# A change to a kernel

A Trainium2 kernel in raw Bass. Each change is traced through the code before it is run; then its result is given, and at the end why.

## The inputs

From the reference program:

~~~python
D_MODEL = 1024
BATCH = 1
SEQ = 256
DEPTH = 2
N_MIXERS = 2
HEAD_DIM = 64
MEM_LEN = 256
MEM_HEADS = 4
MIX_HEADS = D_MODEL // HEAD_DIM - MEM_HEADS
SWA_Q_HEADS = MIX_HEADS
SWA_KV_HEADS = MIX_HEADS // 4
WINDOW = 128
BLOCK = 128
DIFF_HEADS = MIX_HEADS // 2
DIFF_V_DIM = 2 * HEAD_DIM
N_EXPERTS = 64
TOP_K = 8
N_GROUPS = 8
TOPK_GROUPS = 4
EXPERT_HIDDEN = D_MODEL // 4
SHARED_HIDDEN = D_MODEL // 4
ROUTED_SCALE = 2.5
MOE_BLOCK = 256
DN_ALPHA = (2.0 * DEPTH) ** 0.25
DN_BETA = (8.0 * DEPTH) ** -0.25
LN_EPS = 1e-5
NEG = -1e30
kernel_name = 'hybrid_swa_sink_diffattn_memxattn_moe_deepnorm'
_drawn_inputs = setup_inputs
def setup_inputs(seed: int = 0) -> dict:
    key = jax.random.key(seed)
    ks = jax.random.split(key, 24)
    D = D_MODEL
    n_a = (DEPTH + 1) // 2
    n_b = DEPTH // 2
    sd = D ** -0.5
    nrm = lambda k, shape, scale: jax.random.normal(k, shape, jnp.float32) * scale
    qa, kva = SWA_Q_HEADS * HEAD_DIM, SWA_KV_HEADS * HEAD_DIM
    qb, vb = DIFF_HEADS * 2 * HEAD_DIM, DIFF_HEADS * DIFF_V_DIM
    mq = MEM_HEADS * HEAD_DIM
    w_in_a = jnp.concatenate([nrm(ks[0], (n_a, D, qa + kva), sd),
                              nrm(ks[1], (n_a, D, kva), sd * DN_BETA),
                              nrm(ks[2], (n_a, D, mq), sd)], axis=-1)
    w_in_b = jnp.concatenate([nrm(ks[3], (n_b, D, 2 * qb), sd),
                              nrm(ks[4], (n_b, D, vb), sd * DN_BETA),
                              nrm(ks[5], (n_b, D, mq), sd)], axis=-1)
    w_mem_kv = jnp.concatenate([nrm(ks[6], (DEPTH, D, mq), sd),
                                nrm(ks[7], (DEPTH, D, mq), sd * DN_BETA)], axis=-1)
    return {
        'x': nrm(ks[8], (BATCH, SEQ, D), 1.0),
        'mem': nrm(ks[9], (BATCH, MEM_LEN, D), 1.0),
        'w_in_a': w_in_a,
        'sinks': nrm(ks[10], (n_a, SWA_Q_HEADS), 0.5),
        'w_in_b': w_in_b,
        'lambda_qk': nrm(ks[11], (n_b, 4, HEAD_DIM), 0.1),
        'subln_g': 1.0 + nrm(ks[12], (n_b, DIFF_V_DIM), 0.02),
        'w_mem_kv': w_mem_kv,
        'w_out': nrm(ks[13], (DEPTH, D, D), sd * DN_BETA),
        'ln_g': 1.0 + nrm(ks[14], (DEPTH, 2, D), 0.02),
        'ln_b': nrm(ks[15], (DEPTH, 2, D), 0.02),
        'w_router': nrm(ks[16], (DEPTH, D, N_EXPERTS), sd),
        'router_bias': nrm(ks[17], (DEPTH, N_EXPERTS), 0.01),
        'w_gate': nrm(ks[18], (DEPTH, N_EXPERTS, D, EXPERT_HIDDEN), sd),
        'w_up': nrm(ks[19], (DEPTH, N_EXPERTS, D, EXPERT_HIDDEN), sd),
        'w_down': nrm(ks[20], (DEPTH, N_EXPERTS, EXPERT_HIDDEN, D), EXPERT_HIDDEN ** -0.5 * DN_BETA),
        'w_shared_gate': nrm(ks[21], (DEPTH, D, SHARED_HIDDEN), sd),
        'w_shared_up': nrm(ks[22], (DEPTH, D, SHARED_HIDDEN), sd),
        'w_shared_down': nrm(ks[23], (DEPTH, SHARED_HIDDEN, D), SHARED_HIDDEN ** -0.5 * DN_BETA),
    }
def setup_inputs(seed=0):
    import zlib
    import numpy as np
    out = dict(_drawn_inputs(seed))
    spreads = {}
    factors = {'sinks': 2.99, 'subln_g': 3.894}
    for name, (base, spread) in spreads.items():
        noise = np.random.default_rng([zlib.crc32(name.encode()), seed]).standard_normal(out[name].shape)
        drawn = base * np.exp(spread * noise) if base else spread * noise
        out[name] = __import__('jax').numpy.asarray(drawn.astype(out[name].dtype))
    for name, factor in factors.items():
        out[name] = (out[name] * factor).astype(out[name].dtype)
    return out
~~~

## The kernel

This version passes the check below. Parts that the changes do not touch are left out, as marked.

~~~python
import math
from contextlib import ExitStack
import numpy as np
import concourse.bass as bass
from concourse import mybir
F32 = mybir.dt.float32
BF16 = mybir.dt.bfloat16
F32R = mybir.dt.float32r
I32 = mybir.dt.int32
ALU = mybir.AluOpType
ACT = mybir.ActivationFunctionType
AX_X = mybir.AxisListType.X
P = 128
D = 1024
# ... lines 15 to 17 left out
DEPTH = 2
# ... lines 19 to 22 left out
NE = 64
NGROUP = 8
PER_GROUP = NE // NGROUP
TOPK_GROUPS = 4
HID = D // 4
# ... lines 28 to 31 left out
WINDOW = 128
KV_COLS = 2 * KV_HEADS * HD
KT = D // P
TT = SEQ // P
FT = HID // P
SLOTS = 64
TILE_SLOTS = SLOTS // TT
NO_SLOT = 1.0e6
RING = 4
PAIRS = NE // 2
UNROLL = RING // 2
MATRIX = KT * HID
REGION = 6
# ... lines 45 to 50 stand in the diff
RES_OCTET = RES_PAIR // OCT_PAIRS
HEADS_EARLY, HEADS_LATE = slice(0, 10), slice(10, 12)
MASKED = -1.0e32
BIG = 1.0e30
NBUF = 4
BATCH = 4
# ... lines 57 to 66 left out
def build_trunk(nc, x_in, xT_in, memT_in, w_in_a, sinks, w_in_b, lambda_qk, subln_g, w_mem_kv, w_out, ln_g, ln_b,
# ... lines 68 to 111 left out
    with ExitStack() as ctx:
        def sb(name, shape, dt=F32):
            return ctx.enter_context(nc.sbuf_tensor(name, shape, dt))
        named = {}
        def sem(name):
            if name not in named:
                named[name] = ctx.enter_context(nc.semaphore(name))
            return named[name]
# ... lines 120 to 126 left out
        work_at = nc.sbuf_base
# ... lines 128 to 130 left out
        def over(name, shape, at, dt=F32):
            return nc.alloc_sbuf_tensor_at(name, shape, dt, offset=at)
# ... lines 133 to 139 left out
        heads = over("heads", [P, TT, 768], xhalf_at + 8192)
        xg = work[:, 0:4096].rearrange("p (k s) -> p k s", k=KT)
# ... lines 142 to 152 stand in the diff
        scratch = acc[:].rearrange("p t n -> p (t n)")
        score = [scratch[:, i * 257:(i + 1) * 257] for i in range(NBUF)]
        prob = [scratch[:, 1028 + i * 257:1028 + (i + 1) * 257] for i in range(3)] + [work[:, 8192:8449]]
        soft = [over(f"soft{i}", [P, 256], xhalf_at + 1024 * i) for i in range(3)] + [work[:, 8450:8706]]
# ... lines 157 to 161 left out
        ident_bf = sb("ident_bf", [P, P], BF16)
        ones = sb("ones", [P, P], BF16)
# ... lines 164 to 170 stand in the diff
        slots_in_tile = slot_no[:].rearrange("p (t s) -> p t s", s=TILE_SLOTS)
        lower = sb("lower", [P, NGROUP, NGROUP])
        sinkrow = sb("sinkrow", [P, MIX_HEADS])
        biasrow = sb("biasrow", [P, DEPTH, NE])
        lamrow = over("lamrow", [P, 4, HD], xhalf_at + 6144)
        sublnrow = over("sublnrow", [P, 2 * HD], xhalf_at + 7168)
        lamv = sb("lamv", [P, 8])
# ... lines 178 to 189 left out
        hsT = route[:].rearrange("p (f i) t e -> p f (i t e)", f=FT)
        top2 = sb("top2", [P, TT, NGROUP, 8])
        gsc = sb("gsc", [P, TT, NGROUP])
# ... lines 193 to 206 stand in the diff
        cmax = sb("cmax", [P, 1])
# ... lines 208 to 210 left out
        banks = [ctx.enter_context(nc.psum_tensor(f"bank{i}", [P, 512], F32)) for i in range(8)]
        yb = banks[0:2]
        sums = banks[4:8]
        up_bank, gate_bank = banks[2], banks[3]
        gather_bank = (0, 1, 2, 0, 1, 2, 0, 2)
        first_gather_bank = (0, 2, 1, 3, 0, 1, 2, 0)
        yend_bank = (yb[1][:, 0:256], gate_bank[:, 0:256])
# ... lines 218 to 224 left out
        def item_loads(it):
            l, name = it
            at = place_of[it]
# ... lines 228 to 248 left out
        def matrices(first, n=1):
# ... lines 250 to 320 left out
        def by_column(row):
            return row.rearrange("p (m k) -> p k m", k=KT)
        def by_chunk(row):
# ... lines 324 to 330 stand in the diff
        def _(sp):
# ... lines 332 to 335 left out
            def load_part(it, part):
                dst, src = item_loads(it)[part]
                sp.dma_start(dst, src).then_inc(sem(f"landed_{it[1]}_{part}"), 16)
# ... lines 339 to 393 left out
            def last_up(l, units):
                sp.wait_ge(sem(f"hidden_{l}"), units)
                dst = matrices(matrix_at(1, 0, 1), 2).rearrange("p (e k n) -> p e k n", e=2, k=KT)
                src = w_up[l, PAIRS - 1].rearrange("p e (k n) -> p e k n", k=KT)
                for half in range(2):
                    ks = slice(half * KT // 2, (half + 1) * KT // 2)
                    sp.dma_start(dst[:, :, ks, :], src[:, :, ks, :]).then_inc(sem(f"up_landed{UNROLL + half}_{l}"), 16)
# ... lines 401 to 408 stand in the diff
                sp.sem_inc(sem(f"up_landed0_{l}"), 16)
                expert(l, 1, 0, 1)
            def load_up_apart(l):
                sp.dma_start(up_apart, by_k(w_up[l, 0, :, 0, :])).then_inc(sem(f"up_apart_{l}"), 16)
# ... lines 413 to 415 left out
            rows = [[(biasrow[:], router_bias.rearrange("(o a) b -> o a b", o=1).broadcast_to([P, DEPTH, NE])),
# ... lines 417 to 421 left out
            def load_rows(l):
                for dst, src in rows[l]:
                    sp.dma_start(dst, src).then_inc(sem("rows"), 16)
            def load_norm(n, extra):
                sp.wait_ge(sem(f"hidden_{n // 2}"), extra * PAIRS + (RES_PAIR + 1))
# ... lines 427 to 431 left out
            for l in range(DEPTH):
                for it in pre[l]:
                    if it[1] in before_it[l]:
                        used(sp, (l, before_it[l][it[1]]))
                    elif l > 0:
                        of_pair = 0 if place_of[it] >= REGION else 1
                        sp.wait_ge(sem(f"down_done_{l - 1}"), extra * NE + (NE - RING + 2 * of_pair + 2))
# ... lines 439 to 448 left out
                    if it == (0, "out0"):
                        load_rows(0)
                        for i, w in enumerate((ln_g, ln_b)):
                            sp.dma_start(lnrow[:, i, :], w[0, 0:1, :].broadcast_to([P, D])).then_inc(sem("lnrow0"), 16)
                        load_x()
                        pair(0, 0, 0, 2)
                    if it == (1, "in2"):
# ... lines 456 to 462 stand in the diff
                        for e in range(2):
# ... lines 464 to 540 left out
                with sp.If(extra > 0):
                    with sp.Fori(0, extra) as r:
# ... lines 543 to 546 left out
                            sp.sem_inc(sem(f"down_rest{e}_{l}"), 16)
# ... lines 548 to 553 stand in the diff
                            reload_down(l, before + UNROLL * i, i - 1, 1)
# ... lines 555 to 568 left out
            def store(t, cols):
                sp.dma_start(out[0, t * P:(t + 1) * P, cols], x[:, t, cols]).then_inc(sem("out"), 16)
# ... lines 571 to 579 left out
        def _(pool):
            made = sem("const")
            n = 0
            def step(ins):
                nonlocal n
                n += 1
                ins.then_inc(made, 1)
                pool.wait_ge(made, n)
            step(pool.memset(ident[:], 0.0))
            step(pool.affine_select(out=ident[:], in_=ident[:], compare_op=ALU.not_equal, fill=1.0, base=0,
                                    pattern=[[-1, P]], channel_multiplier=1))
            step(pool.tensor_copy(ident_bf[:], ident[:]))
            step(pool.memset(ones[:], 1.0))
            step(pool.affine_select(out=before[:], in_=ones[:], compare_op=ALU.is_gt, fill=0.0, base=0,
                                    pattern=[[1, P]], channel_multiplier=-1))
# ... lines 595 to 598 left out
            step(pool.affine_select(out=negdist[:], in_=negdist[:], compare_op=ALU.is_ge, fill=MASKED, base=P,
                                    pattern=[[-1, 2 * P]], channel_multiplier=1))
            step(pool.affine_select(out=negdist[:], in_=negdist[:], compare_op=ALU.is_ge, fill=MASKED,
                                    base=WINDOW - 1 - P, pattern=[[1, 2 * P]], channel_multiplier=-1))
# ... lines 603 to 612 stand in the diff
            step(pool.memset(eps[:], LN_EPS))
            assert n == CONSTS
            for l in range(DEPTH):
                base = 0 if l == 0 else len(jobs[0])
# ... lines 617 to 659 left out
        def _(pe):
# ... lines 661 to 675 left out
            def product(dst, pairs):
                for n, (a, b) in enumerate(pairs):
                    last = pe.matmul(dst, a, b, start=(n == 0), stop=(n == len(pairs) - 1))
                return last
# ... lines 680 to 683 left out
            for l in range(DEPTH):
# ... lines 685 to 872 left out
                        pe.wait_ge(sem("turned"), pbase + first_product(l, j))
# ... lines 874 to 883 left out
                    pe.wait_ge(sem("turned"), m0 + len(pair))
# ... lines 885 to 979 left out
                pe.wait_ge(sem("rows"), ROWS[l] * 16)
# ... lines 981 to 996 left out
                pe.wait_ge(sem("const"), CONSTS)
# ... lines 998 to 1003 left out
                product(bank[:, TT * NE:2 * TT * NE], [(ones[:], both)]).then_inc(sem("group"), 1)
# ... lines 1005 to 1007 left out
                def s_(name):
# ... lines 1009 to 1015 stand in the diff
                        if earlier:
                            chunk_out(O, earlier[-1])
                        if backs is None and k == 0:
                            pe.wait_ge(sem(f"shared_silu_{l}"), TT)
# ... lines 1020 to 1026 stand in the diff
                        for t in range(TT):
# ... lines 1028 to 1044 stand in the diff
                    b = j % 2
                    pe.wait_ge(s_(f"gate_landed{2 * b}"), rs * 16 + 16)
# ... lines 1047 to 1061 left out
                def up(U, j, rs, kept, r, place, by_halves=False):
                    b = j % 2
                    pe.wait_ge(s_("hT_ready"), U + 1)
                    pe.wait_ge(s_(f"up_landed{2 * b}"), rs * 16 + 16)
                    if not by_halves:
                        pe.wait_ge(s_(f"up_landed{2 * b + 1}"), rs * 16 + 16)
                    for e in range(2):
                        if kept:
                            pe.wait_ge(s_(f"kept_1{e}"), 16)
                    w = [up_view(b, e) for e in range(2)]
# ... lines 1072 to 1078 stand in the diff
                            pe.wait_ge(s_(f"up_landed{2 * b + 1}"), rs * 16 + 16)
                        for e in range(2):
                            last = pe.matmul(up_bank[slots_of(e), 0:HID], xg[:, k, slots_of(2 * j + e)], w[e][:, k, :],
                                             start=(k == 0), stop=(k == KT - 1))
                    last.then_inc(s_("hidden"), 1)
                def turn_h(U):
                    pe.wait_ge(s_("h_ready"), U + 1)
# ... lines 1086 to 1097 stand in the diff
                            w.append(resident_view(2, e))
                        else:
                            w.append(down_view(b, e))
                    pe.wait_ge(s_("hT_ready"), U + 2)
                    for half in range(2):
                        if half == 0:
                            pe.wait_ge(s_("xg_act"), 4 * gathers + 1)
                        else:
                            pe.wait_ge(s_("xg_dve"), 4 * gathers + 1)
                            pe.wait_ge(s_("back_ready"), turned + 1)
                            pe.wait_ge(s_("gcol_ready"), turned + 1)
# ... lines 1109 to 1126 stand in the diff
                    for e in range(2):
                        pe.wait_ge(s_(f"down_landed{2 * b + e}"), r * (STEPS * 16) + STEPS * 16)
                        w.append(down_view(b, e))
                    pe.wait_ge(s_("hT_ready"), U + 2)
                    for part, (dst, cols) in enumerate([(yb[0][:], slice(0, 512)), (yend_bank[0], slice(512, 768)),
# ... lines 1132 to 1134 left out
                                pe.wait_ge(s_(f"down_rest{e}"), r * 16 + 16)
# ... lines 1136 to 1171 stand in the diff
                    for q in ((), (0,), (1, 2), (3,))[shared or 0]:
# ... lines 1173 to 1189 stand in the diff
                    for j in range(OCT_PAIRS):
                        unit(r, RES_OCTET, j, shared=j, kept=(j == 0), kept_before=(j == 1))
                    with pe.Fori(RES_OCTET + 1, OCTETS - 1) as o:
                        for j in range(OCT_PAIRS):
                            unit(r, o, j)
# ... lines 1195 to 1201 stand in the diff
                    scatter_end(1).then_inc(s_("rounded"), 1)
                for n in (2, 0, 3, 1):
# ... lines 1204 to 1209 stand in the diff
            src = bank_at(G[0, f"k{n}"])
# ... lines 1211 to 1218 left out
        def _(act):
# ... lines 1220 to 1223 left out
            def copy(dst, src):
                return act.activation(dst, src, ACT.Copy)
            def scaled(dst, src):
                return act.activation(dst, src, ACT.Copy, scale=SCALE)
            for it, part in (((0, "in1"), 0), ((0, "in1"), 1), ((0, "in0"), 0), ((0, "in0"), 1)):
                dst, src = item_loads(it)[part]
# ... lines 1230 to 1233 left out
            for l in range(DEPTH):
# ... lines 1235 to 1290 left out
                        .then_inc(sem("turned"), 1)
# ... lines 1292 to 1342 left out
                act.activation(rsc[:], bank_of(g, TT, NE), ACT.Exp, scale=-1.0).then_inc(read, 1)
# ... lines 1344 to 1346 left out
                def shared_out(t, r):
                    act.wait_ge(sem(f"shared_turned_{l}"), r * TT + (t + 1))
                    copy(hsT[:, :, t * P:(t + 1) * P], shared_hT.rearrange("p (f s) -> p f s", f=FT)).then_inc(sem(f"shared_hT_{l}"), 1)
                def s_(name):
                    return sem(f"{name}_{l}")
                def silu(U):
                    act.wait_ge(s_("gated"), U + 1)
                    act.activation(sg, gate_bank[:, 0:HID], ACT.Silu).then_inc(s_("silu"), 1)
# ... lines 1355 to 1396 stand in the diff
                act.sem_inc(s_("shared_hT"), 1)
                act.wait_ge(s_("routed"), 1)
# ... lines 1399 to 1407 stand in the diff
                    for j in range(OCT_PAIRS):
                        unit(r, RES_OCTET, j, shared=j)
# ... lines 1410 to 1416 left out
                act.activation(passed, x[:, 1, :], ACT.Copy, scale=-1.0 / D, accum_out=mv[:, 1, 0:1]).then_inc(sem("mean_less"), 1)
                norm_std(2 * l + 1, 0)
                act.wait_ge(sem("mean_less"), l + 1)
                act.activation(passed, x[:, 1, :], ACT.Square, bias=mv[:, 1, 0:1], accum_out=mv[:, 1, 1:2]).then_inc(sem("stats"), 1)
                act.wait_ge(sem("stats"), TT * (2 * l + 1) + 2)
                act.activation(std[:, 1, :], mv[:, 1, 1:2], ACT.Sqrt, scale=1.0 / D, bias=eps[:]).then_inc(sem("std"), 1)
        @block.vector
        def _(dve):
# ... lines 1425 to 1431 left out
            def copy(dst, src):
                return dve.tensor_copy(dst, src)
# ... lines 1434 to 1455 left out
            for l in range(DEPTH):
# ... lines 1457 to 1492 left out
                    dve.wait_ge(sem("rows"), ROWS[1] * 16)
# ... lines 1494 to 1591 left out
                dve.wait_ge(sem("rows"), ROWS[l] * 16)
# ... lines 1593 to 1628 left out
                def s_(name):
                    return sem(f"{name}_{l}")
                def equal(dst, slots, e, n, r):
                    dve.wait_ge(s_("slots_set"), r + 1)
                    shape = [P, TT, n, slots.shape[-1]]
# ... lines 1634 to 1642 stand in the diff
                dve.wait_ge(sem("chosen"), l + 1)
                shared_hidden(0)
                g = G[l, "rank"]
# ... lines 1646 to 1668 left out
                dve.tensor_tensor(gp[2], gate[:], gp[1], ALU.subtract).then_inc(s_("gates_set"), 1)
                one_hot(0, 0, 0, 0)
                def gathered(O, bank_of_chunk=gather_bank):
# ... lines 1672 to 1730 stand in the diff
                    last_octet = True
                    for j in range(OCT_PAIRS):
                        unit(r, OCTETS - 1, j, last=(j == OCT_PAIRS - 1))
# ... lines 1734 to 1777 left out
~~~

## The check

Each version is built for the chip and then run in the instruction-level simulator with its race detector on. The run must end, and the outputs must be finite and agree with the reference within bounds. A version can fail by a data race, a semaphore race, a deadlock, NaN or inf, wrong values, a read of memory that it has not written, or a refusal by the build. The simulator fills memory that was never written with NaN and refuses most reads of bytes that still belong to an earlier tile.

## Change 1, to the kernel above

~~~diff
--- before.py
+++ after.py
@@ -45,6 +45,8 @@
 STEPS = PAIRS // UNROLL
 OCTET = 8
 OCT_PAIRS = OCTET // 2
+QUAD = 4
+QUADS = NE // QUAD
 OCTETS = NE // OCTET
 RES_PAIR = 16
 RES_STEP = RES_PAIR // UNROLL
@@ -142,11 +144,10 @@
         hidrow = work[:, 4096:4352]
         hT = [work[:, c:c + 256].rearrange("p (f s) -> p f s", f=FT) for c in (4352, 4864)]
         sg = work[:, 4608:4864]
-        yhalf = over("yhalf", [P, 2, D], work_at + 4 * 5120, F32R)
         yend = [work[:, 5120 + c:5120 + c + 256] for c in (512, 768)]
         hot8 = over("hot8", [P, TT, OCTET * TILE_SLOTS], work_at + 4 * 7168, F32R)
-        back = [over(f"back{i}", [P, P], work_at + 4 * (8192 + P * i), F32R) for i in range(OCT_PAIRS)]
-        hot_tile = [over(f"hot_tile{i}", [P, TT, 2 * TILE_SLOTS], work_at + 4 * (8704 + 64 * i), BF16) for i in range(2)]
+        back = [over(f"back{i}", [P, TT, P], work_at + 4 * (8192 + TT * P * i), F32R) for i in range(OCT_PAIRS // 2)]
+        hot_tile = [over(f"hot_tile{i}", [P, TT, QUAD * TILE_SLOTS], work_at + 4 * (8704 + P * i), BF16) for i in range(2)]
         sgs = work[:, 3584:4096].rearrange("p (t n) -> p t n", t=TT)
         hsrow = work[:, 7680:8192].rearrange("p (t n) -> p t n", t=TT)
         shared_wd = acc[:]
@@ -164,7 +165,9 @@
         zeros = sb("zeros", [P, 512], BF16)
         before = sb("before", [P, P], BF16)
         negdist = over("negdist", [P, 2 * P], xhalf_at + 3072)
+        apart_at = nc.sbuf_base
         apart = sb("apart", [P, FT, D])
+        yhalf = [over(f"yhalf{t}", [P, 2, D], at, F32R) for t, at in enumerate((work_at + 4 * 5120, apart_at))]
         up_apart = work[:, 5120:7168].rearrange("p (k n) -> p k n", k=KT)
         iota0 = sb("iota0", [P, TT * TILE_SLOTS])
         slot_no = sb("slot_no", [P, TT * TILE_SLOTS])
@@ -193,14 +196,15 @@
         cmp1 = sb("cmp1", [P, TT, NGROUP, NGROUP])
         cmp2 = sb("cmp2", [P, TT, NGROUP, NGROUP])
         grank = sb("grank", [P, TT, NGROUP])
-        gmask = sb("gmask", [P, TT, NGROUP])
+        gmask = gsc
         goff = sb("goff", [P, TT, NGROUP])
         top8 = sb("top8", [P, TT, 8])
         chosen = sb("chosen", [P, TT, NE], BF16)
         gparts = sb("gparts", [P, TT, NE, 3], BF16)
         gcol = sb("gcol", [P, OCT_PAIRS])
-        own_block = sb("own_block", [P, 2 * TT, 3])
-        slot_parts = sb("slot_parts", [P, 2 * TT, 3])
+        own_block = sb("own_block", [P, TT, QUAD, 3])
+        slot_parts = cmp1[:].rearrange("p t g h -> p t (g h)")[:, :, 0:QUAD * 3]
+        gend = lamv[:, 5:6]
         gsum = sb("gsum", [P, TT])
         grec = sb("grec", [P, TT])
         rank = sb("rank", [P, TT, NE])
@@ -324,7 +328,7 @@
             return row.rearrange("p (k m) -> p k m", k=KT)
         block = ctx.enter_context(nc.Block())
         IDENT = 2
-        CONSTS = 15
+        CONSTS = 19
         ROWS = (2, 5)
         WARM = 9
         @block.sync
@@ -401,8 +405,9 @@
             def reload(l, units, i, b, kept=False):
                 reload_gate(l, units, i, b, kept)
                 reload_up(l, units, i, b, kept)
-            def next_down(l):
-                sp.dma_start(apart[:], w_down[l, 1, :, 1, :].rearrange("p (f n) -> p f n", f=FT)).then_inc(sem("down_apart"), 16)
+            def load_down_apart(l):
+                sp.dma_start(apart[:], w_down[l, 1, :, 1, :].rearrange("p (f n) -> p f n", f=FT)).then_inc(sem(f"up_apart_{l}"), 16)
+            def next_down_rest(l):
                 sp.sem_inc(sem(f"down_landed{RING - 1}_{l}"), 16)
                 expert(l, 1, RING - 1, 2)
             def next_up(l):
@@ -456,7 +461,8 @@
                         used(sp, (1, "in3"))
                         next_up(1)
                     if it == (l, ("shared", "out1")[l]):
-                        next_down(l)
+                        load_down_apart(l)
+                        next_down_rest(l)
                     if it == (l, ("out1", "shared")[l]):
                         expert(l, 0, 2, 1)
                     if it[1] == ("out0", "in2")[l]:
@@ -548,6 +554,7 @@
                         reload(l, before + 2, 0, 1)
                         reload_down(l, before + 1, 0, 0)
                         sp.wait_ge(sem(f"rounded_{l}"), r + 1)
+                        load_down_apart(l)
                         load_up_apart(l)
                         with sp.Fori(1, RES_STEP) as i:
                             reload(l, before + UNROLL * i + 1, i, 0)
@@ -603,10 +610,13 @@
             step(pool.iota(iota0[:], pattern=[[0, TT], [1, TILE_SLOTS]], base=1,
                            channel_multiplier=0, allow_small_or_imprecise_dtypes=True))
             step(pool.memset(own_block[:], 1.0))
-            step(pool.affine_select(out=own_block[:], in_=own_block[:], compare_op=ALU.is_ge, fill=0.0, base=0,
-                                    pattern=[[-TILE_SLOTS, 2 * TT], [0, 3]], channel_multiplier=1))
-            step(pool.affine_select(out=own_block[:], in_=own_block[:], compare_op=ALU.is_ge, fill=0.0, base=TILE_SLOTS - 1,
-                                    pattern=[[TILE_SLOTS, 2 * TT], [0, 3]], channel_multiplier=-1))
+            for first, block in ((0, own_block[:, 0]), (QUAD // 2, own_block[:, 1, 0:2]), (0, own_block[:, 1, 2:4])):
+                wide = block.shape[1]
+                row = first * TILE_SLOTS
+                step(pool.affine_select(out=block, in_=block, compare_op=ALU.is_ge, fill=0.0, base=-row,
+                                        pattern=[[-TILE_SLOTS, wide], [0, 3]], channel_multiplier=1))
+                step(pool.affine_select(out=block, in_=block, compare_op=ALU.is_ge, fill=0.0, base=row + TILE_SLOTS - 1,
+                                        pattern=[[TILE_SLOTS, wide], [0, 3]], channel_multiplier=-1))
             step(pool.memset(lower[:], 1.0))
             step(pool.affine_select(out=lower[:], in_=lower[:], compare_op=ALU.is_gt, fill=0.0, base=0,
                                     pattern=[[1, NGROUP], [-1, NGROUP]], channel_multiplier=0))
@@ -1009,7 +1019,7 @@
                     return sem(f"{name}_{l}")
                 def chunk_out(O, c):
                     pe.wait_ge(s_(("xg_act", "xg_dve")[c % 2]), 4 * O + c // 2 + 2)
-                def gather(O, backs, bank_of_chunk=gather_bank):
+                def gather(O, backs, bank_of_chunk=gather_bank, hTs=None):
                     pe.wait_ge(s_("hot8_ready"), O + 1)
                     for k in range(KT):
                         earlier = [c for c in range(k) if bank_of_chunk[c] == bank_of_chunk[k]]
@@ -1020,7 +1030,7 @@
                         if backs is None and k == 2:
                             pe.wait_ge(sem(f"shared_h_{l}"), TT)
                         if k == 2 and backs is not None:
-                            pe.wait_ge(s_("hT_ready"), backs)
+                            pe.wait_ge(s_("hT_ready"), hTs)
                         if k == 1 and backs is not None:
                             pe.wait_ge(s_("back_ready"), backs + 1)
                             pe.wait_ge(s_("gcol_ready"), backs + 1)
@@ -1028,17 +1038,21 @@
                             last = product(banks[bank_of_chunk[k]][:, t * 256:(t + 1) * 256],
                                            [(xhalf[:, part, t, k * P:(k + 1) * P], hot8[:, t, :]) for part in range(2)])
                         last.then_inc(s_("gathered"), 1)
-                def turn_back(U, e, b):
-                    pe.wait_ge(s_("hot_ready"), U + 1)
-                    pe.wait_ge(s_("back_ready"), U + 1)
-                    pe.wait_ge(s_("gcol_ready"), U + 1)
-                    hots = hot_tile[b][:].rearrange("p t s -> p (t s)")
-                    product(banks[1][:, 128:140], [(hots, gparts[:, :, bass.ds(e, 2), :].rearrange("p t e i -> p t (e i)"))])
-                    pe.transpose(banks[1][:, 0:64].bitcast(BF16), hots, ident_bf[:]).then_inc(s_("hot_used"), 1)
+                def turn_back(Q, e, q):
+                    pe.wait_ge(s_("hot_ready"), Q + 1)
+                    pe.wait_ge(s_("back_ready"), Q + 1)
+                    pe.wait_ge(s_("gcol_ready"), Q + 1)
+                    for t in range(TT):
+                        hots = hot_tile[q][:, t, :]
+                        product(banks[1][:, P + 12 * t:P + 12 * t + 12],
+                                [(hots, gparts[:, t, bass.ds(e, QUAD), :].rearrange("p e i -> p (e i)"))])
+                        last = pe.transpose(banks[1][:, 64 * t:64 * t + 64].bitcast(BF16), hots, ident_bf[:])
+                    last.then_inc(s_("hot_used"), 1)
                 def slots_of(e, t=None):
                     first, n = (e * SLOTS, SLOTS) if t is None else (e * SLOTS + t * TILE_SLOTS, TILE_SLOTS)
                     return slice(first, first + n)
-                def rows_of(t, e=None):
+                def rows_of(odd, t, e=None):
+                    t = t ^ odd
                     first, n = (t * 2 * TILE_SLOTS, 2 * TILE_SLOTS) if e is None else ((2 * t + e) * TILE_SLOTS, TILE_SLOTS)
                     return slice(first, first + n)
                 def gate(U, O, j, rs, kept, first):
@@ -1072,7 +1086,7 @@
                     if kept:
                         w = [resident_view(1, e) for e in range(2)]
                     if place == 0:
-                        pe.wait_ge(s_("up_apart"), r * 16 + 16)
+                        pe.wait_ge(s_("up_apart"), r * 32 + 32)
                         w[0] = up_apart
                     for k in range(KT):
                         if by_halves and k == KT // 2:
@@ -1086,12 +1100,12 @@
                     for f in range(FT):
                         last = pe.transpose(hT_bank[:, f * P:(f + 1) * P], hidrow[:, f:HID:FT], ident[:])
                     last.then_inc(s_("h_turned"), 1)
-                def down(U, b, rs, gathers, turned, kept, is_apart):
+                def down(U, b, rs, gathers, turned, kept, is_apart, r):
                     w = []
                     for e in range(2):
                         pe.wait_ge(s_(f"down_landed{2 * b + e}"), rs * 16 + 16)
                         if is_apart and e == 1:
-                            pe.wait_ge(sem("down_apart"), (l + 1) * 16)
+                            pe.wait_ge(s_("up_apart"), r * 32 + 32)
                             w.append(apart)
                         elif kept and kept_down(l, e):
                             pe.wait_ge(s_(f"kept_2{e}"), 16)
@@ -1109,18 +1123,20 @@
                         for f in range(FT):
                             for t in range(TT):
                                 for e in range(2):
-                                    last = pe.matmul(yb[half][rows_of(t, e), :], hT[b][:, f, slots_of(e, t)],
+                                    last = pe.matmul(yb[half][rows_of(b, t, e), :], hT[b][:, f, slots_of(e, t)],
                                                      w[e][:, f, half * 512:half * 512 + 512], start=(f == 0), stop=(f == FT - 1))
                         last.then_inc(s_("down_done"), 1)
-                def scatter_half(half, b):
+                def scatter_half(half, q, odd, place_of_tile):
                     for n in range(2):
                         for t in range(TT):
-                            pe.matmul(sums[2 * t + half][:], back[b][rows_of(t), :],
-                                      yhalf[rows_of(t), n, half * 512:half * 512 + 512], start=False, stop=False)
+                            rows = rows_of(odd, t)
+                            pe.matmul(sums[2 * t + half][:], back[q][rows, t, :],
+                                      yhalf[place_of_tile[t]][rows, n, half * 512:half * 512 + 512], start=False, stop=False)
                 def scatter_end(i):
                     for t in range(TT):
-                        last = pe.matmul(sums[2 * t + 1][:, i * 256:(i + 1) * 256], back[OCT_PAIRS - 1][rows_of(t), :].bitcast(F32),
-                                         yend[i][rows_of(t), :], start=False, stop=False)
+                        rows = rows_of(1, t)
+                        last = pe.matmul(sums[2 * t + 1][:, i * 256:(i + 1) * 256], back[1][rows, t, :].bitcast(F32),
+                                         yend[i][rows, :], start=False, stop=False)
                     return last
                 def down_last(r, U, b):
                     w = []
@@ -1136,36 +1152,47 @@
                         for f in range(FT):
                             for t in range(TT):
                                 for e in range(2):
-                                    last = pe.matmul(dst[rows_of(t, e), :], hT[b][:, f, slots_of(e, t)], w[e][:, f, cols],
+                                    last = pe.matmul(dst[rows_of(b, t, e), :], hT[b][:, f, slots_of(e, t)], w[e][:, f, cols],
                                                      start=(f == 0), stop=(f == FT - 1))
                         if part == 1:
                             last.then_inc(s_("end_ready"), 1)
                         else:
                             last.then_inc(s_("down_done"), 1)
-                def scatter(U, b):
+                def scatter(U, q, odd, place_of_tile):
                     pe.wait_ge(s_("y_parted"), 2 * U + 2)
                     for half in range(2):
-                        scatter_half(half, b)
-                def unit(r, o, j, place=3, last=False, kept=False, kept_before=False, shared=None):
+                        scatter_half(half, q, odd, place_of_tile)
+                def scatter_quad(U, q):
+                    pe.wait_ge(s_("y_parted"), 2 * U + 2)
+                    for half in range(2):
+                        for t in range(TT):
+                            for n in range(2):
+                                pe.matmul(sums[2 * t + half][:], back[q][:, t, :], yhalf[t][:, n, half * 512:half * 512 + 512],
+                                          start=False, stop=False)
+                def unit(r, o, j, place=3, last=False, kept=False, kept_before=False, shared=None, early=False):
                     O = r * OCTETS + o
                     U = O * OCT_PAIRS + j
                     b = j % 2
                     rs = 2 * O + j // 2
+                    turned = 2 * O + (1, 2, 2, 3)[j]
                     if shared in (1, 2):
                         pe.wait_ge(sem(f"shared_hT_{l}"), r * TT + (shared + 1))
                     gate(U, O, j, rs, kept, place == 0)
                     if last:
-                        scatter(U - 2, j - 2)
-                        down(U - 1, 1 - b, 2 * O + (j - 1) // 2, O + 1, U + 1, False, False)
+                        scatter_quad(U - 2, 0)
+                        down(U - 1, 1 - b, 2 * O + (j - 1) // 2, O + 1, 2 * O + 2, False, False, r)
                         up(U, j, rs, kept, r, place, by_halves=True)
-                        scatter(U - 1, j - 1)
+                        scatter(U - 1, 1, 0, (0, 1))
                         turn_h(U)
                         down_last(r, U, b)
                         return
                     up(U, j, rs, kept, r, place)
-                    if place > 1:
-                        scatter(U - 2, (j - 2) % OCT_PAIRS)
-                    turn_back(U + 1, OCTET * o + 2 * j + 2, 1 - b)
+                    if place in (2, 3) and early:
+                        scatter(U - 2, 0, b, (0, 0))
+                    elif b == 1 and not early:
+                        scatter_quad(U - 2, 1 - j // 2)
+                    if b == 1:
+                        turn_back(2 * O + j // 2 + 1, OCTET * o + 2 * j + 2, 1 - j // 2)
                     turn_h(U)
                     if shared in (0, 1):
                         shared_turn(shared, r)
@@ -1173,17 +1200,17 @@
                         shared_down(q, r)
                     ahead = j == OCT_PAIRS - 1
                     if ahead:
-                        gather(O + 1, U + 2)
+                        gather(O + 1, turned, hTs=U + 2)
                     if place > 0:
-                        down(U - 1, 1 - b, 2 * O + (j - 1) // 2, O + 1 + ahead, U + 2, kept_before, place == 2)
+                        down(U - 1, 1 - b, 2 * O + (j - 1) // 2, O + 1 + ahead, turned, kept_before, place == 2, r)
                 pe.wait_ge(sem("xlo"), TT * (l + 1))
                 with pe.Fori(0, rounds) as r:
                     gather(r * OCTETS, None, first_gather_bank)
                     chunk_out(r * OCTETS, 5)
                     pe.wait_ge(s_("gates_set"), 1)
-                    turn_back(r * PAIRS, 0, 0)
+                    turn_back(r * QUADS, 0, 0)
                     for j in range(OCT_PAIRS):
-                        unit(r, 0, j, place=j)
+                        unit(r, 0, j, place=j, early=True)
                     with pe.Fori(1, RES_OCTET) as o:
                         for j in range(OCT_PAIRS):
                             unit(r, o, j)
@@ -1195,7 +1222,7 @@
                     for j in range(OCT_PAIRS):
                         unit(r, OCTETS - 1, j, last=(j == OCT_PAIRS - 1))
                     pe.wait_ge(s_("y_parted"), r * (2 * PAIRS) + (2 * PAIRS - 1))
-                    scatter_half(0, OCT_PAIRS - 1)
+                    scatter_half(0, 1, 1, (0, 0))
                     pe.wait_ge(s_("y_first"), r * (2 * PAIRS) + 2 * PAIRS)
                     scatter_end(0)
                     pe.wait_ge(s_("y_parted"), r * (2 * PAIRS) + 2 * PAIRS)
@@ -1204,6 +1231,9 @@
                     pe.matmul(sums[n][:, 0:2], zeros[:, 0:P], zeros[:, 0:2], start=False, stop=True).then_inc(s_("summed"), 1)
         def by_expert(row):
             return row.rearrange("p (e t s) -> p t e s", t=TT, s=TILE_SLOTS)
+        def tile_rows(j):
+            half = P // TT
+            return [(slice(h * half, (h + 1) * half), h ^ j % 2, 2 * (j // 2) + (h ^ j % 2)) for h in range(2)]
         def by_tile(bank):
             return bank[:].rearrange("p (t e s) -> p t e s", t=TT, s=TILE_SLOTS)
         def kv_heads(eng, copy, n):
@@ -1355,42 +1385,48 @@
                 def hT_out(U, b):
                     act.wait_ge(s_("h_turned"), U + 1)
                     copy(hT[b], hT_bank.rearrange("p (f s) -> p f s", f=FT)).then_inc(s_("hT_ready"), 1)
-                def y_out(U, j):
-                    act.wait_ge(s_("gcol_ready"), U + 2)
+                def y_out(O, j, early):
+                    U = O * OCT_PAIRS + j
+                    act.wait_ge(s_("gcol_ready"), 2 * O + j // 2 + 2)
                     for half in range(2):
+                        part = slice(half * 512, half * 512 + 512)
                         act.wait_ge(s_("down_done"), 2 * U + half + 1)
-                        act.activation(yhalf[:, 0, half * 512:half * 512 + 512], yb[half][:], ACT.Copy, scale=gcol[:, j:j + 1])\
-                           .then_inc(s_("y_first"), 1)
+                        for rows, t, g in tile_rows(j):
+                            last = act.activation(yhalf[0 if early else t][rows, 0, part], yb[half][rows, :], ACT.Copy,
+                                                  scale=gcol[rows, g:g + 1])
+                        last.then_inc(s_("y_first"), 1)
                 def y_end(r, U):
-                    act.wait_ge(s_("gcol_ready"), U + 2)
                     act.wait_ge(s_("down_done"), 2 * U + 1)
-                    act.activation(yhalf[:, 0, 0:512], yb[0][:], ACT.Copy, scale=gcol[:, OCT_PAIRS - 1:OCT_PAIRS]).then_inc(s_("y_first"), 1)
+                    act.activation(yhalf[0][:, 0, 0:512], yb[0][:], ACT.Copy, scale=gend).then_inc(s_("y_first"), 1)
                     act.wait_ge(s_("end_ready"), r + 1)
-                    act.activation(yend[0], yend_bank[0], ACT.Copy, scale=gcol[:, OCT_PAIRS - 1:OCT_PAIRS]).then_inc(s_("y_first"), 1)
+                    act.activation(yend[0], yend_bank[0], ACT.Copy, scale=gend).then_inc(s_("y_first"), 1)
                 def gathered(O, bank_of_chunk=gather_bank):
                     for k in range(0, KT, 2):
                         act.wait_ge(s_("gathered"), KT * O + k + 2)
                         copy(by_expert(xg[:, k, :]), by_tile(banks[bank_of_chunk[k]])).then_inc(s_("xg_act"), 1)
-                def back_out(U, b):
-                    act.wait_ge(s_("hot_used"), U + 3)
-                    copy(back[b][:], banks[1][:, 0:64].bitcast(BF16)).then_inc(s_("back_ready"), 1)
-                def unit(r, o, j, first=False, last=False, shared=None):
+                def back_out(Q, q):
+                    act.wait_ge(s_("hot_used"), Q + 3)
+                    copy(back[q][:].rearrange("p t n -> p (t n)"), banks[1][:, 0:P].bitcast(BF16)).then_inc(s_("back_ready"), 1)
+                def unit(r, o, j, early=False, last=False, shared=None):
                     O = r * OCTETS + o
                     U = O * OCT_PAIRS + j
                     silu(U)
                     if last:
-                        y_out(U - 1, (j - 1) % OCT_PAIRS)
+                        y_out(O, j - 1, False)
                         hT_out(U, j % 2)
                         y_end(r, U)
                         return
-                    back_out(U + 1, (j + 1) % OCT_PAIRS)
+                    if j % 2 == 1:
+                        back_out(2 * O + j // 2 + 1, 1 - j // 2)
                     hT_out(U, j % 2)
                     if shared in (0, 1):
                         shared_out(shared, r)
                     if j == OCT_PAIRS - 1:
                         gathered(O + 1)
-                    if not first:
-                        y_out(U - 1, (j - 1) % OCT_PAIRS)
+                    if j > 0:
+                        y_out(O, j - 1, early and j < 3)
+                    elif not early:
+                        y_out(O - 1, OCT_PAIRS - 1, False)
                 act.sem_inc(s_("xg_act"), 1)
                 act.sem_inc(s_("back_ready"), 1)
                 act.sem_inc(s_("hT_ready"), 1)
@@ -1399,9 +1435,9 @@
                 rounds = act.value_load(nround_i[0:1, l:l + 1], min_val=0, max_val=3) + 1
                 with act.Fori(0, rounds) as r:
                     gathered(r * OCTETS, first_gather_bank)
-                    back_out(r * PAIRS, 0)
+                    back_out(r * QUADS, 0)
                     for j in range(OCT_PAIRS):
-                        unit(r, 0, j, first=(j == 0))
+                        unit(r, 0, j, early=True)
                     with act.Fori(1, RES_OCTET) as o:
                         for j in range(OCT_PAIRS):
                             unit(r, o, j)
@@ -1634,9 +1670,16 @@
                     slots = slots.rearrange("p t (u s) -> p t u s", u=1).broadcast_to(shape)
                     ranks = rank[:, :, bass.ds(e, n)].rearrange("p t (e o) -> p t e o", o=1).broadcast_to(shape)
                     return dve.tensor_tensor(dst.rearrange("p t (e s) -> p t e s", e=n), slots, ranks, ALU.is_equal)
-                def one_hot(U, e, b, r):
-                    dve.wait_ge(s_("hot_used"), U + 1)
-                    equal(hot_tile[b][:], slots_in_tile, e, 2, r).then_inc(s_("hot_ready"), 1)
+                def one_hot(Q, e, q, r):
+                    dve.wait_ge(s_("hot_used"), Q + 1)
+                    dve.wait_ge(s_("slots_set"), r + 1)
+                    for t, place, first, n in ((0, 0, 0, QUAD), (1, 0, 2, 2), (1, 2, 0, 2)):
+                        shape = [P, n, TILE_SLOTS]
+                        slots = slots_in_tile[:, t, :].rearrange("p (u s) -> p u s", u=1).broadcast_to(shape)
+                        ranks = rank[:, t, bass.ds(e + first, n)].rearrange("p (e o) -> p e o", o=1).broadcast_to(shape)
+                        dst = hot_tile[q][:, t, place * TILE_SLOTS:(place + n) * TILE_SLOTS]
+                        last = dve.tensor_tensor(dst.rearrange("p (e s) -> p e s", e=n), slots, ranks, ALU.is_equal)
+                    last.then_inc(s_("hot_ready"), 1)
                 def one_hot8(O, e, r):
                     dve.wait_ge(s_("gathered"), KT * O + 1)
                     equal(hot8[:], slots_in_tile, e, OCTET, r).then_inc(s_("hot8_ready"), 1)
@@ -1672,59 +1715,68 @@
                     for k in range(1, KT, 2):
                         dve.wait_ge(s_("gathered"), KT * O + k + 2)
                         copy(by_expert(xg[:, k, :]), by_tile(banks[bank_of_chunk[k]])).then_inc(s_("xg_dve"), 1)
-                def slot_gates(U, j):
-                    dve.wait_ge(s_("back_ready"), U + 2)
-                    dve.scalar_tensor_tensor(out=slot_parts[:].rearrange("p b i -> p (b i)"), in0=banks[1][:, 128:140], scalar=1.0,
-                                             in1=own_block[:].rearrange("p b i -> p (b i)"), op0=ALU.mult, op1=ALU.mult,
-                                             accum_out=gcol[:, j:j + 1]).then_inc(s_("gcol_ready"), 1)
+                def slot_gates(Q, q):
+                    dve.wait_ge(s_("back_ready"), Q + 2)
+                    for t in range(TT):
+                        last = dve.scalar_tensor_tensor(out=slot_parts[:, t, :], in0=banks[1][:, P + 12 * t:P + 12 * t + 12], scalar=1.0,
+                                                        in1=own_block[:, t].rearrange("p e i -> p (e i)"), op0=ALU.mult, op1=ALU.mult,
+                                                        accum_out=gcol[:, 2 * q + t:2 * q + t + 1])
+                    last.then_inc(s_("gcol_ready"), 1)
                 def hidden(U):
                     dve.wait_ge(s_("silu"), U + 1)
                     dve.wait_ge(s_("hidden"), U + 1)
                     dve.tensor_tensor(hidrow, sg, up_bank[:, 0:HID], ALU.mult).then_inc(s_("h_ready"), 1)
-                def y_out(U, j):
-                    dve.wait_ge(s_("gcol_ready"), U + 2)
+                def y_out(O, j, early):
+                    U = O * OCT_PAIRS + j
+                    dve.wait_ge(s_("gcol_ready"), 2 * O + j // 2 + 2)
                     for half in range(2):
                         part = slice(half * 512, half * 512 + 512)
                         dve.wait_ge(s_("y_first"), 2 * U + half + 1)
-                        dve.scalar_tensor_tensor(out=yhalf[:, 1, part], in0=yb[half][:], scalar=gcol[:, j:j + 1],
-                                                 in1=yhalf[:, 0, part].bitcast(F32), op0=ALU.mult, op1=ALU.subtract)\
-                           .then_inc(s_("y_parted"), 1)
+                        for rows, t, g in tile_rows(j):
+                            y = yhalf[0 if early else t]
+                            last = dve.scalar_tensor_tensor(out=y[rows, 1, part], in0=yb[half][rows, :], scalar=gcol[rows, g:g + 1],
+                                                            in1=y[rows, 0, part].bitcast(F32), op0=ALU.mult, op1=ALU.subtract)
+                        last.then_inc(s_("y_parted"), 1)
                 def y_end(U):
-                    dve.wait_ge(s_("gcol_ready"), U + 2)
                     dve.wait_ge(s_("y_first"), 2 * U + 1)
-                    dve.scalar_tensor_tensor(out=yhalf[:, 1, 0:512], in0=yb[0][:], scalar=gcol[:, OCT_PAIRS - 1:OCT_PAIRS],
-                                             in1=yhalf[:, 0, 0:512].bitcast(F32), op0=ALU.mult, op1=ALU.subtract)\
+                    dve.scalar_tensor_tensor(out=yhalf[0][:, 1, 0:512], in0=yb[0][:], scalar=gend,
+                                             in1=yhalf[0][:, 0, 0:512].bitcast(F32), op0=ALU.mult, op1=ALU.subtract)\
                        .then_inc(s_("y_parted"), 1)
                     dve.wait_ge(s_("down_done"), 2 * U + 2)
-                    dve.tensor_scalar(yend[1], yend_bank[1], gcol[:, OCT_PAIRS - 1:OCT_PAIRS], None, ALU.mult).then_inc(s_("y_parted"), 1)
-                def unit(r, o, j, first=False, last=False):
+                    dve.tensor_scalar(yend[1], yend_bank[1], gend, None, ALU.mult).then_inc(s_("y_parted"), 1)
+                def unit(r, o, j, early=False, last=False):
                     O = r * OCTETS + o
                     U = O * OCT_PAIRS + j
-                    b = j % 2
                     if last:
-                        y_out(U - 1, (j - 1) % OCT_PAIRS)
+                        y_out(O, j - 1, False)
+                        for rows, t, g in tile_rows(j):
+                            dve.tensor_copy(gend[rows], gcol[rows, g:g + 1])
                         hidden(U)
                         dve.memset(hsrow, 0.0).then_inc(s_("shared_rest"), 1)
                         dve.tensor_scalar(slot_no[:], slot_no[:], float(TILE_SLOTS), None, ALU.add).then_inc(s_("slots_set"), 1)
                         one_hot8(O + 1, 0, r + 1)
-                        one_hot(U + 1, 0, 0, r + 1)
+                        one_hot(2 * O + 2, 0, 0, r + 1)
                         y_end(U)
                         return
-                    one_hot(U + 1, OCTET * o + 2 * j + 2, 1 - b, r)
+                    if j % 2 == 1:
+                        one_hot(2 * O + j // 2 + 1, OCTET * o + 2 * j + 2, 1 - j // 2, r)
                     hidden(U)
-                    slot_gates(U + 1, (j + 1) % OCT_PAIRS)
+                    if j % 2 == 1:
+                        slot_gates(2 * O + j // 2 + 1, 1 - j // 2)
                     if j == 0 and not last_octet:
                         one_hot8(O + 1, OCTET * o + OCTET, r)
                     if j == OCT_PAIRS - 1:
                         gathered(O + 1)
-                    if not first:
-                        y_out(U - 1, (j - 1) % OCT_PAIRS)
+                    if j > 0:
+                        y_out(O, j - 1, early and j < 3)
+                    elif not early:
+                        y_out(O - 1, OCT_PAIRS - 1, False)
                 with dve.Fori(0, rounds) as r:
                     last_octet = False
                     gathered(r * OCTETS, first_gather_bank)
-                    slot_gates(r * PAIRS, 0)
+                    slot_gates(r * QUADS, 0)
                     for j in range(OCT_PAIRS):
-                        unit(r, 0, j, first=(j == 0))
+                        unit(r, 0, j, early=True)
                     with dve.Fori(1, OCTETS - 1) as o:
                         for j in range(OCT_PAIRS):
                             unit(r, o, j)
~~~

### Trace

**Step 1, the hunks.**
- QUAD = 4, QUADS = 16.
- `yhalf` becomes two F32R tensors, one at work word 5120, one over `apart`. `back` becomes 2 × [P, 2, 128]; `hot_tile` becomes [P, 2, 128] BF16.
- `gmask = gsc`, `slot_parts` inside `cmp1`, `gend = lamv[:, 5:6]`, `own_block` [P, 2, 4, 3].
- CONSTS 15 to 19, with six selects on `own_block`.
- SP: `apart` is loaded every round, on `up_apart_{l}`; the wait is r*32+32.
- PE: `turn_back` per quad in odd units, row swap in odd units, `scatter_quad`, new `turned` counts.
- ACT and DVE: `y_out` split by row halves; `back_out`, `one_hot`, `slot_gates` per quad; `gend` copies in the last unit.

**Step 2, constants and layout.** The old code had 1+2 steps on `own_block`, the new has 1+6, so 15+4 = 19, and `assert n == CONSTS` agrees. Tile 0 selects p in 32i..32i+31. For tile 1, experts 0,1 use row=64 (p 64..127) and experts 2,3 use row=0. `one_hot` builds tile 1 with `(1, 0, 2, 2), (1, 2, 0, 2)`: places 0,1 hold experts 2,3 and places 2,3 hold experts 0,1. These match. The loop name `block` is local to the pool function.

`rows_of(odd, t, e)` sends tile 0 of an odd pair to rows 64..127 and tile 1 to 0..63. `tile_rows(1)` yields (0:64, t=1, g=1), (64:128, t=0, g=0). `slot_gates` fills `gcol[:, 2*q+t]`, so each row half takes its own gate.

**Step 3, space.** `back` covers words 8192..8704 as before. `hot_tile` grows from 8704..8832 to 8704..8960. The width of `work` is in left-out lines, so this end cannot be checked. Named tensors: `gmask` −64 B, `slot_parts` −48 B, `own_block` +48 B, so they shrink.

**Step 4, quad counts.** `back_ready` starts at 1. Quad 2O is turned at j=3 of octet O−1, or before the loop; quad 2O+1 at j=1; quad 2O+2 at j=3. The `down` waits are turned+1 = 2O+2, 2O+3, 2O+3, 2O+4 for j=0..3, exactly the counts available. The last unit passes 2O+2, so it waits for 2O+3: right, since that unit turns nothing. For O=7, `one_hot(2 * O + 2, 0, 0, r + 1)` is Q=16, and the next round starts at r*QUADS = 16. `back_out` waits for hot_used Q+3 and `one_hot` for Q+1, the old offsets in the new unit. No count is short.

**Step 5, bank 1 before `turn_back`.** Could it overwrite results of `down` still being read? In a middle octet at j=1, `scatter_quad(U - 2, 1)` first waits for y_parted 2(U−2)+2, so both readers are done. At j=3 the same holds with q=0. In the first octet at j=1 there is no scatter, but no `down` has run yet; `turn_back` waits for back_ready and gcol_ready 2O+2, which empties the previous quad, and `chunk_out(r * OCTETS, 5)` emptied the gather. The two transposes and two products are single start matmuls on separate columns, so cleared written-bits harm nothing.

**Step 6, even units lost their y_parted wait.** At j=2 of a middle octet, `down(U - 1)` overwrites yb[0] and yb[1], still holding pair U−2. Its own hT_ready wait does not cover `y_out(U-2)`, since ACT does `hT_out(U-1)` first. But `turn_h(U)` comes earlier on PE and waits for h_ready U+1. That increment is `hidden(U)` on DVE, after DVE's `y_out` of U−2; it also waits for `silu(U)`, which follows ACT's `y_out` of U−2. The Trainium skill states that the ScalarE and VectorE queues are strict FIFO, so both bank readers are finished. This is the place where the removed wait mattered, and `pe.wait_ge(s_("h_ready"), U + 1)` carries it.

**Step 7, reuse of `yhalf` and `back`.** Pair j=0 of the next quad writes `yhalf` after its `down`, in PE unit 1 behind `scatter_quad`. `back[1]` is rewritten after `turn_back(2O+1)`, again behind that scatter. In the first octet pairs 0 and 1 go wholly into `yhalf[0]` (`early and j < 3`) and are scattered one at a time with `(0, 0)`; odd = b is right for U−2. Pair 2 is the first to write `yhalf[1]`, after down_done of pair 2, hence after `down(1)` read `apart`. Pairs 2 and 3 together fill every row before the first `scatter_quad`.

**Step 8, the end of a round.** `scatter_quad(U - 2, 0)` takes pairs 28 and 29; `scatter(U - 1, 1, 0, (0, 1))` takes pair 30; pair 31 lies wholly in `yhalf[0]`, and `scatter_half(0, 1, 1, (0, 0))` and `scatter_end` use rows_of(1, t). `y_end` on ACT writes `yhalf[0]` after down_done 2U+1, and `down_last` stands behind `scatter(U-1)`.

`gend` has no increment of its own. The copies precede `hidden(U)` on DVE; its h_ready leads through `turn_h`, `hT_out` and `down_last` to the down_done that `y_end` awaits. DVE's own read follows through y_first. The gate columns were awaited at 2O+3 in `y_out(O, 2)`.

**Step 9, `gcol` overwrite.** Columns 2,3 are refilled at j=1, after `y_out(O-1, 3)` of unit 0; DVE waits there for the `back_out` of ACT unit 1. Columns 0,1 are refilled at j=3, after `y_out(O, 1)` of unit 2. Safe.

**Step 10, the DMA into `apart`.** Two DMAs of 16 per round and both waits at r*32+32: only both landings meet it, and the next round's pair is issued after `rounded`, which follows all scatters. In layer 1 the load at "out1" must follow layer 0's last read of `yhalf[1]`, that is `scatter` of pair 30. A down_done wait of 64 covers that, because `down_last` comes after it; a wait of 62 alone would not. The item order and the places are left out, so which wait precedes "out1" cannot be read. The layer-1 `used(sp, (1, "in3"))` would also cover it if it comes first.

**Step 11, aliases and legality.** `slot_parts` is touched by DVE only, after routing on the same engine. Reads of `gsc` after `gmask` and the use of `lamv` column 5 stand in left-out lines. `scalar_tensor_tensor` has one PSUM and one SBUF input with the same start rows, and half-tile outputs start at 0 or 64. The `yb` banks pass from ACT to DVE through y_first, so the two never read one bank together.

**Step 12, deadlock.** At j=3: DVE `one_hot`, PE `turn_back`, ACT `back_out`, DVE `hidden` and `slot_gates`, PE `turn_h`, gather. Each wait looks backward along these orders. In the last unit `down(U-1)` feeds `y_out`, then `hidden(U)`, then `turn_h`; `up(U)` does not depend on them. No cycle.

**Step 13, weighing.** No printed line gives a fault. The riskiest new access is the overwrite of the `yb` banks in even units, closed by the h_ready wait of `turn_h`. The remaining doubts are unseen: the end of `work`, the layer-1 load of `apart` and the aliases. The forecast is that the check passes.

Verdict before the run: it passes the check (chance of passing: 75 in 100).

### Result

The version passed the check. It also gave the right result on a Trainium2 chip.

## Why change 1 passed

A near version failed with a data race:

~~~text
RaceCondition: Single-core race (core 0)
WRITE(slot_parts) without proper synchronization with prior op WRITE(slot_parts) which is DVE instruction #183, but this WRITE is only synchronized with DVE instructions through #181.
[cut]
~~~

From that version to this one:

~~~diff
--- before.py
+++ after.py
@@ -204,5 +204,5 @@
         gcol = sb("gcol", [P, OCT_PAIRS])
         own_block = sb("own_block", [P, TT, QUAD, 3])
-        slot_parts = sb("slot_parts", [P, QUAD * 3])
+        slot_parts = cmp1[:].rearrange("p t g h -> p t (g h)")[:, :, 0:QUAD * 3]
         gend = lamv[:, 5:6]
         gsum = sb("gsum", [P, TT])
@@ -1020,5 +1020,5 @@
                 def chunk_out(O, c):
                     pe.wait_ge(s_(("xg_act", "xg_dve")[c % 2]), 4 * O + c // 2 + 2)
-                def gather(O, backs, bank_of_chunk=gather_bank):
+                def gather(O, backs, bank_of_chunk=gather_bank, hTs=None):
                     pe.wait_ge(s_("hot8_ready"), O + 1)
                     for k in range(KT):
@@ -1031,5 +1031,5 @@
                             pe.wait_ge(sem(f"shared_h_{l}"), TT)
                         if k == 2 and backs is not None:
-                            pe.wait_ge(s_("hT_ready"), backs)
+                            pe.wait_ge(s_("hT_ready"), hTs)
                         if k == 1 and backs is not None:
                             pe.wait_ge(s_("back_ready"), backs + 1)
@@ -1201,5 +1201,5 @@
                     ahead = j == OCT_PAIRS - 1
                     if ahead:
-                        gather(O + 1, turned)
+                        gather(O + 1, turned, hTs=U + 2)
                     if place > 0:
                         down(U - 1, 1 - b, 2 * O + (j - 1) // 2, O + 1 + ahead, turned, kept_before, place == 2, r)
@@ -1719,5 +1719,5 @@
                     dve.wait_ge(s_("back_ready"), Q + 2)
                     for t in range(TT):
-                        last = dve.scalar_tensor_tensor(out=slot_parts[:], in0=banks[1][:, P + 12 * t:P + 12 * t + 12], scalar=1.0,
+                        last = dve.scalar_tensor_tensor(out=slot_parts[:, t, :], in0=banks[1][:, P + 12 * t:P + 12 * t + 12], scalar=1.0,
                                                         in1=own_block[:, t].rearrange("p e i -> p (e i)"), op0=ALU.mult, op1=ALU.mult,
                                                         accum_out=gcol[:, 2 * q + t:2 * q + t + 1])
~~~

The easiest place to break is `slot_gates`. It used to issue one `scalar_tensor_tensor` per call; now it issues one per tile, two in a row on DVE, with a single increment on `last`. Nothing waits between them, so any bytes that both write are unordered for the checker.

`out=slot_parts[:, t, :]` over the `cmp1` view keeps them apart: elements 0..11 of a partition for tile 0, 64..75 for tile 1. `accum_out` goes to different `gcol` columns. The next call comes after `back_ready`, which ACT raises only after PE's `turn_back`, itself behind its `gcol_ready` wait.

In the near version `slot_parts` was `[P, QUAD * 3]` and both writes used `out=slot_parts[:]`, the same 12 elements. The message names that write, against DVE instruction #183, with synchronization only through #181; the pair is likely the two tile writes of one call. The rule comes from the message: DVE order alone does not order two writes to the same bytes. In the kernel before the change, one write per call and the `back_ready` wait protected the buffer.

No printed line reads `slot_parts`, so harm from this race on a chip is unlikely; not run. The diff also puts the `hT_ready` wait of `gather` back from `turned` (2O+3) to `U + 2` (4O+5), the count used before the change; the message does not name that weaker wait. The even-unit reuse of the `yb` banks is held by `pe.wait_ge(s_("h_ready"), U + 1)`.

The trace in hindsight. Step 6 closed the largest removed wait properly, and steps 4 and 7 to 9 recount correctly. Step 11 was too thin: "`slot_parts` is touched by DVE only" is true but orders nothing. It did not look at the two writes in one call or note that `slot_parts[:, t, :]` separates them, which is what the message caught in the near version.

Steps 3, 10 and 11 left the end of `work`, the layer-1 load of `apart`, and the later reads of `gsc` and `lamv` to left-out lines. The pass shows that the build fits and that the checker found no race there; the chip run gave the right result.

To carry over. When a change turns one instruction per call into a loop on DVE with the increment only on the last and no wait or drain between the trips, check that every output, discarded ones included, gets its own bytes per trip.
